# Reordered TensorE schedule for the windowed (gqa) attention rounds: scores and paired weighing moved to the head of each even step

A Trainium2 kernel in raw Bass, reviewed for correctness before it was run.

## The reference

~~~python
import jax, jax.numpy as jnp
from jax import lax
import numpy as np
import math
D_MODEL = 1024
BATCH = 1
SEQ = 1024
DEPTH = 2
GRID_W = 64
D_GROUP = 256
N_GROUPS = 4
D_MIX = N_GROUPS * D_GROUP
HEAD_DIM = 64
CONV_A_WIDTH = 31
CONV_B_WIDTH = 3
SWA_Q_HEADS = D_GROUP // HEAD_DIM
SWA_KV_HEADS = 2
SWA_WINDOW = 128
SWA_BLOCK = 128
NA_HEADS = D_GROUP // HEAD_DIM
NA_KH_MAX = 8
NA_KW = 16
ROPE_THETA = 10000.0
EPS = 1e-6
NEG_INF = -1e30
SPLIT_SIZES = (
    D_GROUP, D_GROUP, D_GROUP,
    D_GROUP, D_GROUP, D_GROUP, D_GROUP,
    SWA_Q_HEADS * HEAD_DIM, SWA_KV_HEADS * HEAD_DIM,
    SWA_KV_HEADS * HEAD_DIM, D_GROUP,
    NA_HEADS * HEAD_DIM, NA_HEADS * HEAD_DIM,
    NA_HEADS * HEAD_DIM, D_GROUP,
)
D_IN = sum(SPLIT_SIZES)
def rmsnorm(x, g):
    x32 = x.astype(jnp.float32)
    y = x32 * lax.rsqrt(jnp.mean(x32 * x32, axis=-1, keepdims=True) + EPS)
    return y.astype(x.dtype) * g
def layernorm(x, g, b):
    x32 = x.astype(jnp.float32)
    mu = jnp.mean(x32, axis=-1, keepdims=True)
    xc = x32 - mu
    y = xc * lax.rsqrt(jnp.mean(xc * xc, axis=-1, keepdims=True) + EPS)
    return y.astype(x.dtype) * g + b
def depthwise_conv(x, w):
    width, ch = w.shape
    pad = (width - 1) // 2
    return lax.conv_general_dilated(
        x, w[:, None, :], window_strides=(1,), padding=[(pad, pad)],
        dimension_numbers=("NWC", "WIO", "NWC"), feature_group_count=ch)
def rope(x, pos):
    d = x.shape[-1]
    inv_freq = ROPE_THETA ** (-jnp.arange(0, d, 2, dtype=jnp.float32) / d)
    ang = pos[:, None] * inv_freq[None, :]
    cos = jnp.cos(ang)[None, :, None, :].astype(x.dtype)
    sin = jnp.sin(ang)[None, :, None, :].astype(x.dtype)
    x1, x2 = x[..., : d // 2], x[..., d // 2:]
    return jnp.concatenate([x1 * cos - x2 * sin, x2 * cos + x1 * sin], axis=-1)
def conformer_conv(u, v, conv_w, conv_b, ln_g, ln_b):
    h = u * jax.nn.sigmoid(v)
    h = depthwise_conv(h, conv_w) + conv_b
    h = layernorm(h, ln_g, ln_b)
    return jax.nn.silu(h)
def short_gated_conv(bg, cg, xv, conv_w):
    return bg * depthwise_conv(cg * xv, conv_w)
def window_gqa(q, k, v, sink):
    b, s, hq, d = q.shape
    hkv = k.shape[2]
    g = hq // hkv
    nb = s // SWA_BLOCK
    pos = jnp.arange(s, dtype=jnp.float32)
    q = rope(q, pos)
    k = rope(k, pos)
    qb = q.reshape(b, nb, SWA_BLOCK, hkv, g, d)
    pad = ((0, 0), (SWA_BLOCK, SWA_BLOCK), (0, 0), (0, 0))
    kp = jnp.pad(k, pad).reshape(b, nb + 2, SWA_BLOCK, hkv, d)
    vp = jnp.pad(v, pad).reshape(b, nb + 2, SWA_BLOCK, hkv, d)
    kw = jnp.concatenate([kp[:, :-2], kp[:, 1:-1], kp[:, 2:]], axis=2)
    vw = jnp.concatenate([vp[:, :-2], vp[:, 1:-1], vp[:, 2:]], axis=2)
    scores = jnp.einsum("bnqhgd,bnkhd->bnhgqk", qb, kw).astype(jnp.float32) * (d ** -0.5)
    blk = jnp.arange(nb)[:, None, None]
    qpos = blk * SWA_BLOCK + jnp.arange(SWA_BLOCK)[None, :, None]
    kpos = (blk - 1) * SWA_BLOCK + jnp.arange(3 * SWA_BLOCK)[None, None, :]
    valid = (jnp.abs(kpos - qpos) <= SWA_WINDOW) & (kpos >= 0) & (kpos < s)
    scores = jnp.where(valid[None, :, None, None], scores, NEG_INF)
    sink_col = jnp.broadcast_to(sink.astype(jnp.float32).reshape(1, 1, hkv, g, 1, 1),
                                scores.shape[:-1] + (1,))
    p = jax.nn.softmax(jnp.concatenate([scores, sink_col], axis=-1), axis=-1)[..., :-1]
    o = jnp.einsum("bnhgqk,bnkhd->bnqhgd", p.astype(v.dtype), vw)
    return o.reshape(b, s, hq * d)
def neighborhood_attn(q, k, v, rpb):
    b, s, h, d = q.shape
    rows = s // GRID_W
    kh = min(NA_KH_MAX, rows)
    r = jnp.arange(rows)
    r0 = jnp.clip(r - kh // 2, 0, rows - kh)
    row_idx = r0[:, None] + jnp.arange(kh)[None, :]
    qg = q.reshape(b, rows, GRID_W, h, d)
    kg = jnp.take(k.reshape(b, rows, GRID_W, h, d), row_idx, axis=1)
    vg = jnp.take(v.reshape(b, rows, GRID_W, h, d), row_idx, axis=1)
    scores = jnp.einsum("brqhd,brikhd->brhqik", qg, kg).astype(jnp.float32) * (d ** -0.5)
    c = jnp.arange(GRID_W)
    c0 = jnp.clip(c - NA_KW // 2, 0, GRID_W - NA_KW)
    col_ok = (c[None, :] >= c0[:, None]) & (c[None, :] < c0[:, None] + NA_KW)
    dr = row_idx - r[:, None] + (NA_KH_MAX - 1)
    dc = jnp.clip(c[None, :] - c[:, None], -(NA_KW - 1), NA_KW - 1) + (NA_KW - 1)
    bias = jnp.take(rpb[:, dr], dc, axis=-1)
    bias = bias.transpose(1, 0, 3, 2, 4).astype(jnp.float32)
    scores = jnp.where(col_ok[:, None, :], scores + bias[None], NEG_INF)
    p = jax.nn.softmax(scores.reshape(b, rows, h, GRID_W, kh * GRID_W), axis=-1)
    p = p.reshape(scores.shape).astype(v.dtype)
    o = jnp.einsum("brhqik,brikhd->brqhd", p, vg)
    return o.reshape(b, s, h * d)
def hybrid_layer(x, norm_g, w_in, w_out, conv_a_w, conv_a_b, ln_a_g, ln_a_b,
                 conv_b_w, swa_sink, na_rpb):
    b, s, _ = x.shape
    h = rmsnorm(x, norm_g)
    proj = jnp.einsum("bsd,de->bse", h, w_in)
    split_points = np.cumsum(SPLIT_SIZES)[:-1].tolist()
    (a_u, a_v, a_z,
     b_b, b_c, b_x, b_z,
     c_q, c_k, c_v, c_z,
     d_q, d_k, d_v, d_z) = jnp.split(proj, split_points, axis=-1)
    y_a = conformer_conv(a_u, a_v, conv_a_w, conv_a_b, ln_a_g, ln_a_b) * jax.nn.silu(a_z)
    y_b = short_gated_conv(b_b, b_c, b_x, conv_b_w) * jax.nn.silu(b_z)
    y_c = window_gqa(c_q.reshape(b, s, SWA_Q_HEADS, HEAD_DIM),
                     c_k.reshape(b, s, SWA_KV_HEADS, HEAD_DIM),
                     c_v.reshape(b, s, SWA_KV_HEADS, HEAD_DIM), swa_sink) * jax.nn.silu(c_z)
    y_d = neighborhood_attn(d_q.reshape(b, s, NA_HEADS, HEAD_DIM),
                            d_k.reshape(b, s, NA_HEADS, HEAD_DIM),
                            d_v.reshape(b, s, NA_HEADS, HEAD_DIM), na_rpb) * jax.nn.silu(d_z)
    y = jnp.concatenate([y_a, y_b, y_c, y_d], axis=-1)
    return x + jnp.einsum("bse,ed->bsd", y, w_out)
def first_inputs(seed: int = 0) -> dict:
    key = jax.random.key(seed)
    ks = jax.random.split(key, 12)
    f32 = jnp.float32
    x = jax.random.normal(ks[0], (BATCH, SEQ, D_MODEL), f32)
    norm_g = 1.0 + 0.05 * jax.random.normal(ks[1], (DEPTH, D_MODEL), f32)
    w_in = jax.random.normal(ks[2], (DEPTH, D_MODEL, D_IN), f32) * D_MODEL ** -0.5
    w_out = jax.random.normal(ks[3], (DEPTH, D_MIX, D_MODEL), f32) * D_MIX ** -0.5
    conv_a_w = jax.random.normal(ks[4], (DEPTH, CONV_A_WIDTH, D_GROUP), f32) * CONV_A_WIDTH ** -0.5
    conv_a_b = 0.02 * jax.random.normal(ks[5], (DEPTH, D_GROUP), f32)
    ln_a_g = 1.0 + 0.05 * jax.random.normal(ks[6], (DEPTH, D_GROUP), f32)
    ln_a_b = 0.02 * jax.random.normal(ks[7], (DEPTH, D_GROUP), f32)
    conv_b_w = jax.random.normal(ks[8], (DEPTH, CONV_B_WIDTH, D_GROUP), f32) * CONV_B_WIDTH ** -0.5
    swa_sink = jax.random.normal(ks[9], (DEPTH, SWA_Q_HEADS), f32)
    na_rpb = 0.1 * jax.random.normal(ks[10], (DEPTH, NA_HEADS, 2 * NA_KH_MAX - 1, 2 * NA_KW - 1), f32)
    final_norm_g = 1.0 + 0.05 * jax.random.normal(ks[11], (D_MODEL,), f32)
    return {"x": x, "norm_g": norm_g, "w_in": w_in, "w_out": w_out,
            "conv_a_w": conv_a_w, "conv_a_b": conv_a_b, "ln_a_g": ln_a_g, "ln_a_b": ln_a_b,
            "conv_b_w": conv_b_w, "swa_sink": swa_sink, "na_rpb": na_rpb,
            "final_norm_g": final_norm_g}
def first_block(x, norm_g, w_in, w_out, conv_a_w, conv_a_b, ln_a_g, ln_a_b,
              conv_b_w, swa_sink, na_rpb, final_norm_g):
    for l in range(DEPTH):
        x = hybrid_layer(x, norm_g[l], w_in[l], w_out[l], conv_a_w[l], conv_a_b[l],
                         ln_a_g[l], ln_a_b[l], conv_b_w[l], swa_sink[l], na_rpb[l])
    return rmsnorm(x, final_norm_g)
RET_HEADS = 4
RET_QK_DIM = 64
RET_V_DIM = 128
RET_CHUNK = 128
DIFF_HEADS = 4
DIFF_HEAD_DIM = 64
DIFF_V_DIM = 2 * DIFF_HEAD_DIM
Q_BLOCK = 128
FFN_HIDDEN = ((int(math.ceil(8 * D_MODEL / 3)) + 255) // 256) * 256
NORM_EPS = 1e-6
RET_Q_W = RET_HEADS * RET_QK_DIM
RET_V_W = RET_HEADS * RET_V_DIM
DIFF_QK_W = DIFF_HEADS * 2 * DIFF_HEAD_DIM
DIFF_V_W = DIFF_HEADS * DIFF_V_DIM
IN_SPLITS = [RET_Q_W, RET_Q_W, RET_V_W, RET_V_W, DIFF_QK_W, DIFF_QK_W, DIFF_V_W]
IN_WIDTH = sum(IN_SPLITS)
MIX_WIDTH = RET_V_W + DIFF_V_W
def rmsnorm_2(x, g):
    xf = x.astype(jnp.float32)
    y = xf * lax.rsqrt(jnp.mean(xf * xf, axis=-1, keepdims=True) + NORM_EPS)
    return (y * g.astype(jnp.float32)).astype(x.dtype)
def retention_gammas():
    return 1.0 - jnp.exp2(-5.0 - jnp.arange(RET_HEADS, dtype=jnp.float32))
def retention_chunkwise(q, k, v):
    B, S, H, dk = q.shape
    dv = v.shape[-1]
    C = RET_CHUNK
    N = S // C
    dt = q.dtype
    log_g = jnp.log(retention_gammas())
    k = k * jnp.asarray(dk ** -0.5, dt)
    q = q.reshape(B, N, C, H, dk)
    k = k.reshape(B, N, C, H, dk)
    v = v.reshape(B, N, C, H, dv)
    idx = jnp.arange(C, dtype=jnp.float32)
    rel = idx[:, None] - idx[None, :]
    decay = jnp.where(rel[None] >= 0,
                      jnp.exp(jnp.maximum(rel, 0.0)[None] * log_g[:, None, None]),
                      0.0).astype(dt)
    s = jnp.einsum('bnchd,bnshd->bnhcs', q, k) * decay
    inner = jnp.einsum('bnhcs,bnshe->bnche', s, v)
    k_decay = jnp.exp((C - 1 - idx)[:, None] * log_g[None, :]).astype(dt)
    kv = jnp.einsum('bnshd,bnshe->nbhde', k * k_decay[:, :, None], v)
    g_chunk = jnp.exp(C * log_g).astype(dt)[None, :, None, None]
    def step(state, kv_n):
        return g_chunk * state + kv_n, state
    _, states = lax.scan(step, jnp.zeros((B, H, dk, dv), dt), kv)
    q_decay = jnp.exp((idx + 1.0)[:, None] * log_g[None, :]).astype(dt)
    cross = jnp.einsum('bnchd,nbhde->bnche', q * q_decay[:, :, None], states)
    return (inner + cross).reshape(B, S, H, dv)
def alibi_slopes(n):
    return jnp.exp2(-8.0 * jnp.arange(1, n + 1, dtype=jnp.float32) / n)
def diff_attention(q, k, v, lam):
    S = q.shape[1]
    d = q.shape[-1]
    scale = d ** -0.5
    slopes = alibi_slopes(q.shape[2])
    outs = []
    for i in range(S // Q_BLOCK):
        q0 = i * Q_BLOCK
        kend = q0 + Q_BLOCK
        qb = q[:, q0:kend]
        kb = k[:, :kend]
        vb = v[:, :kend]
        s = jnp.einsum('bqhjd,bkhjd->bhjqk', qb, kb).astype(jnp.float32) * scale
        dist = (q0 + jnp.arange(Q_BLOCK, dtype=jnp.float32))[:, None] - jnp.arange(kend, dtype=jnp.float32)[None, :]
        s = s - slopes[None, :, None, None, None] * dist
        s = jnp.where(dist >= 0, s, -jnp.inf)
        p = jax.nn.softmax(s, axis=-1)
        a = p[:, :, 0] - lam * p[:, :, 1]
        outs.append(jnp.einsum('bhqk,bkhe->bqhe', a.astype(vb.dtype), vb))
    return jnp.concatenate(outs, axis=1)
def second_inputs(seed: int = 0) -> dict:
    key = jax.random.key(seed)
    ks = jax.random.split(key, 16)
    f = jnp.float32
    def nrm(k, shape, scale):
        return jax.random.normal(k, shape, f) * scale
    def gain(k, shape):
        return 1.0 + 0.02 * jax.random.normal(k, shape, f)
    return {
        "x": jax.random.normal(ks[0], (BATCH, SEQ, D_MODEL), f),
        "attn_norm": gain(ks[1], (DEPTH, D_MODEL)),
        "w_in": nrm(ks[2], (DEPTH, D_MODEL, IN_WIDTH), D_MODEL ** -0.5),
        "ret_norm": gain(ks[3], (DEPTH, RET_V_DIM)),
        "lambda_q1": nrm(ks[4], (DEPTH, DIFF_HEAD_DIM), 0.1),
        "lambda_k1": nrm(ks[5], (DEPTH, DIFF_HEAD_DIM), 0.1),
        "lambda_q2": nrm(ks[6], (DEPTH, DIFF_HEAD_DIM), 0.1),
        "lambda_k2": nrm(ks[7], (DEPTH, DIFF_HEAD_DIM), 0.1),
        "diff_norm": gain(ks[8], (DEPTH, DIFF_V_DIM)),
        "w_out": nrm(ks[9], (DEPTH, MIX_WIDTH, D_MODEL), MIX_WIDTH ** -0.5),
        "ffn_norm": gain(ks[10], (DEPTH, D_MODEL)),
        "w_gate": nrm(ks[11], (DEPTH, D_MODEL, FFN_HIDDEN), D_MODEL ** -0.5),
        "w_up": nrm(ks[12], (DEPTH, D_MODEL, FFN_HIDDEN), D_MODEL ** -0.5),
        "w_down": nrm(ks[13], (DEPTH, FFN_HIDDEN, D_MODEL), FFN_HIDDEN ** -0.5),
        "final_norm": gain(ks[14], (D_MODEL,)),
    }
def second_block(x, attn_norm, w_in, ret_norm, lambda_q1, lambda_k1, lambda_q2, lambda_k2,
              diff_norm, w_out, ffn_norm, w_gate, w_up, w_down, final_norm):
    B, S, _ = x.shape
    offsets = np.cumsum(IN_SPLITS)[:-1].tolist()
    h = x
    for l in range(DEPTH):
        u = rmsnorm_2(h, attn_norm[l])
        proj = u @ w_in[l]
        rq, rk, rv, rg, dq, dk, dv = jnp.split(proj, offsets, axis=-1)
        ret = retention_chunkwise(rq.reshape(B, S, RET_HEADS, RET_QK_DIM),
                                  rk.reshape(B, S, RET_HEADS, RET_QK_DIM),
                                  rv.reshape(B, S, RET_HEADS, RET_V_DIM))
        ret = rmsnorm_2(ret, ret_norm[l]).reshape(B, S, RET_V_W)
        ret = jax.nn.silu(rg) * ret
        lam_init = 0.8 - 0.6 * math.exp(-0.3 * l)
        lam = (jnp.exp(jnp.sum(lambda_q1[l].astype(jnp.float32) * lambda_k1[l].astype(jnp.float32)))
               - jnp.exp(jnp.sum(lambda_q2[l].astype(jnp.float32) * lambda_k2[l].astype(jnp.float32)))
               + lam_init)
        dif = diff_attention(dq.reshape(B, S, DIFF_HEADS, 2, DIFF_HEAD_DIM),
                             dk.reshape(B, S, DIFF_HEADS, 2, DIFF_HEAD_DIM),
                             dv.reshape(B, S, DIFF_HEADS, DIFF_V_DIM), lam)
        dif = (rmsnorm_2(dif, diff_norm[l]) * (1.0 - lam_init)).reshape(B, S, DIFF_V_W)
        mix = jnp.concatenate([ret, dif], axis=-1)
        h = h + mix @ w_out[l]
        u = rmsnorm_2(h, ffn_norm[l])
        h = h + (jax.nn.silu(u @ w_gate[l]) * (u @ w_up[l])) @ w_down[l]
    return rmsnorm_2(h, final_norm)
def setup_inputs(seed=0):
    out = dict(first_inputs(seed))
    for name, value in second_inputs(seed + 1).items():
        if name != "x":
            out[name + "_2"] = value
    return out
def reference(
    x, norm_g, w_in, w_out, conv_a_w, conv_a_b, ln_a_g, ln_a_b, conv_b_w, swa_sink, na_rpb,
    final_norm_g, attn_norm_2, w_in_2, ret_norm_2, lambda_q1_2, lambda_k1_2, lambda_q2_2,
    lambda_k2_2, diff_norm_2, w_out_2, ffn_norm_2, w_gate_2, w_up_2, w_down_2, final_norm_2,
):
    x = first_block(
        x, norm_g, w_in, w_out, conv_a_w, conv_a_b, ln_a_g, ln_a_b, conv_b_w, swa_sink, na_rpb,
        final_norm_g,
    )
    return second_block(
        x, attn_norm_2, w_in_2, ret_norm_2, lambda_q1_2, lambda_k1_2, lambda_q2_2, lambda_k2_2,
        diff_norm_2, w_out_2, ffn_norm_2, w_gate_2, w_up_2, w_down_2, final_norm_2,
    )
_drawn_inputs = setup_inputs
def setup_inputs(seed=0):
    import zlib
    import numpy as np
    out = dict(_drawn_inputs(seed))
    spreads = {}
    factors = {'conv_a_b': 2.81,
     'ln_a_b': 5.202,
     'swa_sink': 8.0,
     'na_rpb': 5.578,
     'ret_norm_2': 5.15,
     'diff_norm_2': 3.987,
     'ffn_norm_2': 2.963,
     'final_norm_2': 2.85}
    for name, (base, spread) in spreads.items():
        noise = np.random.default_rng([zlib.crc32(name.encode()), seed]).standard_normal(out[name].shape)
        drawn = base * np.exp(spread * noise) if base else spread * noise
        out[name] = __import__('jax').numpy.asarray(drawn.astype(out[name].dtype))
    for name, factor in factors.items():
        out[name] = (out[name] * factor).astype(out[name].dtype)
    return out
~~~

## The kernel before

This version passed the check below.

Parts that the change does not touch are left out, as marked.

~~~python
from contextlib import ExitStack
import numpy as np
import concourse.bass as bass
from concourse import mybir
F32 = mybir.dt.float32
F32R = mybir.dt.float32r
I32 = mybir.dt.int32
ALU = mybir.AluOpType
ACT = mybir.ActivationFunctionType
P = 128
S = 1024
HALF = 512
D = 1024
KC = D // P
NB = S // P
DEPTH = 2
EPS = 1e-6
NEG = -1e30
HD = 64
SCALE = HD ** -0.5
FFN = 2816
HC = FFN // P
GROUPS = (4, 4, 3)
OUT_PAIRS = ((4, 5), (6, 7), (0, 1), (2, 3))
OUT_ORDER = (4, 5, 6, 7, 0, 1, 2, 3)
DOWN = len(GROUPS) * len(OUT_PAIRS)
NP = HC + DOWN
TAPS_A, TAPS_B = 31, 3
GRID_W, KH, KW = 64, 8, 16
ROWS = S // GRID_W
ND = 2 * KH - 1
SKEW = 2 * GRID_W
BEFORE = (28, 24)
BLOCKS = (28 + 2 * KC, 24 + 2 * KC)
W_BLOCKS = tuple(n - KC for n in BLOCKS)
N_W = DEPTH * sum(W_BLOCKS)
SLOTS = 23
BEFORE_FFN = 24 + KC
PAIRS_BEFORE = DEPTH * W_BLOCKS[0] // 2
C_NEXT = 0
C_CAW, C_CAB, C_LNG, C_LNB, C_CBW, C_SINK, C_POST = 8, 70, 72, 74, 76, 82, 86
W1 = 94
C_FN, C_RN, C_DN, C_NLAM = 8, 16, 17, 18
W2 = 19
O2 = DEPTH * W1
O_FIRST = O2 + DEPTH * W2
# ... lines 47 to 49 left out
NPAR = O_FIN2 + 8
GQA_ORDER = (0, 2, 1, 3)
def tiles_of_round(kind, n):
    if kind == "gqa":
        return range(max(0, n - 1), min(NB, n + 2))
    if kind == "na":
        if 2 <= n <= NB - 3:
            return range(n - 2, n + 3)
# ... lines 58 to 85 left out
STEPS = 4 * NB + 8
def heads_step(kind, n):
    return 4 * n + (9 if kind == "dif" else 7)
CUTS = {"gqa": tuple(STEPS * i // 10 for i in range(11)), "na": (0, 8, 16, 24, 33, STEPS), "dif": (0, 7, 14, 20, 34, STEPS)}
# ... lines 90 to 111 left out
KEPT = 2
POOL_SCALES = 2
LATE_SPLIT = 13
PRODUCTS = (("P1", "A11", "B11"), ("P5", "S1", "T1"), ("P6", "S2", "T2"), ("P2", "A12", "B21"),
            ("P7", "S3", "T3"), ("P3", "S4", "B22"), ("P4", "A22", "T4"))
X_HI = {"B11": (30, 31), "T1": (34, 35), "T2": (38, 39), "T3": (42, 43), "T4": (50, 19), "B21": (12, 13), "B22": (20, 21)}
X_LO = {"B11": (32, 33), "T1": (36, 37), "T2": (40, 41), "T3": (44, 45), "T4": (46, 47), "B21": (14, 15), "B22": (22, 23)}
RING = ((8, 9, 10, 11, 16, 17, 18), (0, 1, 3, 5, 2, 4, 6))
W_HI = {"A22": (0, 0), "A11": (0, 1), "A12": (1, 0), "S1": (2, 0), "S3": (2, 1), "S2": (3, 0), "S4": (3, 1)}
W_LO = {"A22": (4, 0), "A11": (4, 1), "A12": (1, 1), "S1": (5, 0), "S3": (5, 1), "S2": (6, 0), "S4": (6, 1)}
G_SLOT, T_SLOT = 48, 49
DOWN_RING = (RING[0], (48, 9, 10, 11, 49, 17, 18))
LAST_SLOTS = {"B11": (30, 31, 32), "T1": (34, 35, 36), "T2": (38, 39, 40), "B21": (33, 37, 41), "T3": (42, 43, 44),
              "B22": (45, 19, 51), "T4": (50, 46, 47)}
SQUARES = (None, 12, 13, 14, 15, 20, 21)
OPERANDS = tuple(x for _, _, x in PRODUCTS)
OP_SLOTS = ((7, T_SLOT), (3, 2))
KEPT_AT = {"B11": 0, "B21": 1, "B22": 2, "T1": 3, "T3": 4, "T2": 5, "T4": 6}
LAST_ORDER = (0, 4, 1, 5, 2, 6, 3, 7)
LO_ORDER = [("B11", 0), ("T1", 0)]
LO_ORDER += [step for i in range(3) for step in (("T3", i), ("T2", i), ("B11", i + 1), ("T1", i + 1))]
LO_ORDER += [("T3", 3), ("T2", 3)] + [(op, i) for op in ("B21", "B22", "T4") for i in range(4)]
HI_ORDER = [(op, i) for i in range(3) for op in ("B11", "T1", "T3", "T2")]
HI_ORDER += [("B11", 3), ("T1", 3), ("B21", 0), ("B21", 1), ("B21", 2), ("T3", 3), ("T2", 3), ("B21", 3)]
HI_ORDER += [(op, i) for op in ("B22", "T4") for i in range(4)]
SUM_ORDER = [(op, i) for i in range(4) for op in ("T1", "T3", "T2", "T4")]
# ... lines 138 to 161 left out
def build(nc, x_in, w_in, w_ffn, par_in, lam_in, rpb_in, c_ident, c_rope, c_gqa, c_na, c_ret, c_alibi, out):
    ctx = ExitStack()
    with ctx:
# ... lines 165 to 190 left out
        x_kept = nc.dram_tensor("x_kept", (P, KEPT, S), F32, kind="Internal").ap()
# ... lines 192 to 199 left out
        x_put_away = nc.dram_tensor("x_put_away", (KC, P, S), F32, kind="Internal").ap()
        bias_rows = nc.dram_tensor("bias_rows", (DEPTH, P, 4 * ND, GRID_W), F32, kind="Internal").ap()
        op_kept = nc.dram_tensor("op_kept", (DEPTH, len(KEPT_AT), HC // 2, P, HALF), F32, kind="Internal").ap()
# ... lines 203 to 211 left out
        ps = ctx.enter_context(nc.psum_tensor("ps", [P, 8, HALF], F32))
        sems = {}
        def signal(name, one=0, two=0, before=0, between=0):
            s = Signal(ctx.enter_context(nc.semaphore(name)), (one, two), before, between)
# ... lines 216 to 280 left out
        x_back = signal("x_back", 16)
        ag, an, ad = (attention_counts(k) for k in ("gqa", "na", "dif"))
        both = {k: ag[k] + an[k] for k in ag}
        scored = signal("scored", both["pieces"], ad["pieces"])
# ... lines 285 to 324 left out
        dve_own = ctx.enter_context(nc.semaphore("dve_own"))
        dve_step = ctx.enter_context(nc.semaphore("dve_step"))
        pool_own = ctx.enter_context(nc.semaphore("pool_own"))
        pool_half = ctx.enter_context(nc.semaphore("pool_half"))
        pool_step = ctx.enter_context(nc.semaphore("pool_step"))
        DIAG_REST = {21: 18, 16: 15, 14: 13}
        ACC, DIAG, DIAG_LN, SQ = 22, 21, 16, (18, 19)
        ACC_X, DIAG_X, FAC_X = 11, 14, 15
        def flat(tensor, first, count):
            return tensor[:, first:first + count, :].rearrange("p a n -> p (a n)")
        def exp_buffer(kind, m):
            if kind == "gqa":
                m %= 4
                return st[:, 16, 3 * P * m:3 * P * (m + 1)] if m < 2 else flat(st, 21, 2)[:, 3 * P * (m - 2):3 * P * (m - 1)]
            if kind == "na":
                return space_hi[:, m % 4, :]
            return space_hi[:, m % 8, :] if m % 8 < 4 else st[:, m % 4, :]
        def exp_buffers(kind):
            return 8 if kind == "dif" else 4
        def turned_buffer(kind, g):
            if kind == "gqa":
                g %= 3
                return flat(st, 21, 2)[:, 3 * P * (g + 2):3 * P * (g + 3)]
            if kind == "na":
                return st[:, (8, 9, 1, 2)[g % 8 // 2], (g % 2) * HALF:(g % 2 + 1) * HALF]
            return st[:, 8 + (g % 4) // 2, (g % 2) * HALF:(g % 2 + 1) * HALF]
# ... lines 351 to 361 left out
        K_HI_NA = (11, 16)
        DIF_K_HI = (14, 16, 17, 22)
# ... lines 364 to 372 left out
        def split_index(kind, n):
            return {"gqa": 1, "na": 1 + NB + 2}[kind] + n + 1
        def rv(n, t):
            return st[:, 14 + n // 2, (n % 2) * HALF + t * P:(n % 2) * HALF + (t + 1) * P]
# ... lines 377 to 671 left out
        def _(pe):
# ... lines 673 to 724 left out
                        for x, w in ((in_hi, w_hi), (in_hi, w_lo), (in_lo, w_hi)):
                            last = pe.matmul(out, x[:, k, tokens], w[:, 0:2, k * P:(k + 1) * P],
                                             start=(k == 0 and b % 2 == 0 and x is in_hi and w is w_hi), stop=(k == KC - 1 and x is in_lo),
                                             skip_group_check=True)
                    if k == 3:
                        for signal_read in read:
                            last.then_inc(signal_read.handle, 1)
                last.then_inc(done.handle, 2)
            def chunk_wait(stack, l, base, ready=lo_ready):
                return lambda k: pe.wait_ge(ready.handle, ready.at(stack, l, base + k + 1))
            def row_sums(tile, bank=4):
                for b in range(NB):
                    last = pe.matmul(ps[:, bank, b:b + 1], tile[:, b * P:(b + 1) * P], ones[:, 0:1], start=True, stop=True)
                last.then_inc(stat_ready.handle, 1)
            def rows_of_half(h):
                pe.wait_ge(half_summed.handle, 2 - h)
                for b in range(h * NB // 2, (h + 1) * NB // 2):
                    last = pe.matmul(ps[:, 7, b:b + 1], st[:, ACC, b * P:(b + 1) * P], ones[:, 0:1], start=True, stop=True)
                return last
            def spread(wait, diag=DIAG, to=(5, 6), half_wait=None):
                if half_wait:
                    pe.wait_ge(half_diag.handle, half_wait)
                pe.wait_ge(diag_ready.handle, wait)
                for slot in (diag, DIAG_REST[diag]):
                    for h in range(2):
                        last = pe.matmul(ps[:, to[h], :], ones_r[:, :], st_r[:, slot, h * HALF:(h + 1) * HALF],
                                         start=(slot == diag), stop=(slot != diag))
                last.then_inc(spread_ready.handle, 1)
            def turn_values(stack, l, k0, tile, banks=(4, 5)):
                for g in range(2):
                    if k0 + g >= 2:
                        pe.wait_ge(vt_taken.handle, vt_taken.at(stack, l, k0 + g - 1))
                    for b in range(4):
                        last = pe.transpose(ps[:, banks[g], b * P:(b + 1) * P],
                                            tile[:, (4 * g + b) * P:(4 * g + b + 1) * P], ident)
                    last.then_inc(vt_ready.handle, 1)
            def attention(stack, l, kind, p0, g0, r0, value, width):
                maps = 2 if kind == "dif" else 1
                units = [(n, t) for n in range(NB) for t in range(4)]
                state = {"p": 0, "g": 0, "free": None, "back": None}
                where = {}
                def scores(u, i):
                    n, t = units[u]
                    if kind == "dif":
                        if t == 0 and i == 0:
                            pe.wait_ge(dif_lo.handle, dif_lo.at(stack, l, 4 + n + 1))
                        q_hi, q_lo = dif_q_hi[:, n % 2, t, :], st_r[:, 4 + t, n * P:(n + 1) * P]
                        k_hi, k_lo = st_r[:, DIF_K_HI[t], :], st_r[:, 18 + t, :]
                        for piece in pieces_of(tiles_of_round(kind, n))[i:i + 1]:
                            cols, p = slice(piece[0] * P, (piece[-1] + 1) * P), state["p"]
                            if p == 2:
                                pe.wait_ge(taken.handle, taken.at(stack, l, 26))
                            if p >= 4:
                                pe.wait_ge(biased.handle, biased.at(stack, l, p0 + p - 2))
                            for q, k in ((q_hi, k_hi), (q_lo, k_hi), (q_hi, k_lo)):
                                for j in range(2):
                                    rows = slice(HD * j, HD * (j + 1))
                                    last = pe.matmul(ps[:, dif_bank(p + j), 0:len(piece) * P], q[rows, :], k[rows, cols],
                                                     start=(q is q_hi and k is k_hi), stop=(k is k_lo))
                                    if k is k_lo:
                                        last.then_inc(scored.handle, 1)
                            state["p"] += 2
                        return
                    if t == 0 and i == 0:
                        pe.wait_ge(qk_lo.handle, qk_lo.at(stack, l, split_index(kind, n)))
                    _, q_hi, q_lo = query_parts(kind, n)
                    c = t // 2
                    _, k_hi, k_lo = key_parts(kind, c)
                    for piece in pieces_of(tiles_of_round(kind, n))[i:i + 1]:
                        p = state["p"]
                        if state["back"]:
                            pe.wait_ge(mixed_out.handle, mixed_out.at(stack, l, state["back"]))
                            state["back"] = None
                        if p >= 2:
                            pe.wait_ge(biased.handle, biased.at(stack, l, p0 + p))
                        cols = slice(piece[0] * P, (piece[-1] + 1) * P)
                        for q, k in ((q_hi, k_hi), (q_lo, k_hi), (q_hi, k_lo)):
                            for j in range(2):
                                rows = slice(HD * j, HD * (j + 1))
                                last = pe.matmul(ps[:, 4 + j, 0:len(piece) * P], q[rows, c, :], k[rows, cols],
                                                 start=(q is q_hi and k is k_hi), stop=(k is k_lo))
                                if k is k_lo:
                                    last.then_inc(scored.handle, 1)
                        state["p"] += 2
                def bank_6_free():
                    if state["free"]:
                        ready, count = state["free"]
                        pe.wait_ge(ready.handle, ready.at(stack, l, count))
                def turn(u, i):
                    n, t = units[u]
                    tiles = tiles_of_round(kind, n)
                    groups = groups_of(tiles)
                    if i >= len(groups):
                        return
                    g = state["g"]
                    if i == 0:
                        if kind == "dif":
                            pe.wait_ge(mixed.handle, mixed.at(stack, l, u + 1))
                        else:
                            pe.wait_ge(expd.handle, expd.at(stack, l, (0 if kind == "gqa" else ag["maps"]) + u + 1))
                    bank_6_free()
                    e = exp_buffer(kind, maps * u)
                    for b, kt in enumerate(groups[i]):
                        c = (kt - tiles[0]) * P
                        last = pe.transpose(ps[:, 6, b * P:(b + 1) * P], e[:, c:c + P], ident)
                    last.then_inc(turned.handle, 1)
                    state["free"] = (turned_out, g0 + g + 1)
                    where.setdefault(u, []).append((g, groups[i]))
                    state["g"] += 1
                def weigh(u):
                    n, t = units[u]
                    tiles = tiles_of_round(kind, n)
                    if t == 0 and n >= 1:
                        pe.wait_ge(raw_heads.handle, raw_heads.at(stack, l, n))
                    for g, group in where[u]:
                        pe.wait_ge(turned_out.handle, turned_out.at(stack, l, g0 + g + 1))
                        for b, kt in enumerate(group):
                            last = pe.matmul(ps[:, 7, t * width:(t + 1) * width],
                                             turned_buffer(kind, g)[:, b * P:(b + 1) * P],
                                             value(t, kt), start=(kt == tiles[0]), stop=(kt == tiles[-1]))
                    if t == 3:
                        last.then_inc(weighted.handle, 1)
                def weigh_pair(u):
                    n, t = units[u]
                    tiles = tiles_of_round(kind, n)
                    if t == 0 and n >= 1:
                        pe.wait_ge(taken_out.handle, taken_out.at(stack, l, r0 + n))
                    place = {}
                    for v in (u, u + 1):
                        for g, group in where[v]:
                            place.update({(v, kt): (g, b) for b, kt in enumerate(group)})
                    g, _ = where[u + 1][-1]
                    pe.wait_ge(turned_out.handle, turned_out.at(stack, l, g0 + g + 1))
                    for kt in tiles:
                        for v in (u, u + 1):
                            g, b = place[v, kt]
                            rows = slice(HD * (v - u), HD * (v - u + 1))
                            last = pe.matmul(weighted_chunks()[rows, t // 2, :], value(t + v - u, kt),
                                             turned_buffer(kind, g)[:, b * P:(b + 1) * P],
                                             start=(kt == tiles[0]), stop=(kt == tiles[-1]))
                    if t == 2:
                        last.then_inc(weighted.handle, 1)
                def turn_back(n):
                    pe.wait_ge(headed.handle, headed.at(stack, l, r0 + n + 1))
                    if kind == "dif":
                        bank_6_free()
                        state["free"] = (mixed_out, r0 + n + 1)
                    else:
                        pe.wait_ge(biased.handle, biased.at(stack, l, p0 + state["p"]))
                        state["back"] = r0 + n + 1
                    for c in range(4 * width // P):
                        last = pe.transpose(ps[:, 6 if kind == "dif" else 4, c * P:(c + 1) * P],
                                            head_buffer(kind, n)[:, c * P:(c + 1) * P], ident)
                    last.then_inc(back.handle, 1)
                def step(u):
                    if 3 <= u < len(units) + 3:
                        turn(u - 3, 0)
                    if u < len(units) and kind == "dif":
                        scores(u, 0)
                        scores(u, 1)
                    for n in range(NB):
                        if u == heads_step(kind, n) + 2:
                            turn_back(n)
                    if kind != "dif":
                        if u % 2 and 5 <= u < len(units) + 5:
                            weigh_pair(u - 5)
                        if u < len(units):
                            scores(u - u % 2, u % 2)
                    elif 4 <= u < len(units) + 4:
                        weigh(u - 4)
                    if 3 <= u < len(units) + 3:
                        turn(u - 3, 1)
                return [lambda u=u: step(u) for u in range(STEPS)]
            for l in range(DEPTH):
                block_of = lambda n, **k: product(0, l, n, in_hi, in_lo, **k)
                def evacuated(n):
                    pe.wait_ge(taken.handle, taken.at(0, l, n))
                block_of(0, before_chunk=chunk_wait(0, l, -8))
                def sums():
                    pe.wait_ge(acc_ready.handle, acc_ready.at(0, l, 0))
                    row_sums(st[:, ACC, :])
                if l:
                    sums()
                block_of(1, between=[None, None if l else sums, None, lambda: spread(diag_ready.at(0, l, 1), to=(4, 5))])
                if l:
                    pe.wait_ge(acc_x_ready.handle, acc_x_ready.at(0, l, 0))
                block_of(2, free=0, bank=6)
                block_of(3)
                for n in (4, 5, 6):
                    block_of(n)
                evacuated(4)
                turn_values(0, l, 0, st[:, 8, :])
                block_of(7)
                pe.wait_ge(vt_taken.handle, vt_taken.at(0, l, 2))
                steps = attention(0, l, "gqa", 0, 0, 0,
                                  lambda t, kt: st[:, 18, kt * P + HD * (t % 2):kt * P + HD * (t % 2 + 1)], HD)
                block_of(8)
                for n in range(9, 19):
                    block_of(n, between=share("gqa", steps, n - 9))
                for n in range(19, 23):
                    block_of(n)
                pe.wait_ge(conv_ready.handle, conv_ready.at(0, l, 1))
                for h in range(2):
                    for c in range(2):
                        last = pe.matmul(ps[:, 4 + h, :], ones[:, :], st[:, 12 + c, h * HALF:(h + 1) * HALF],
                                         start=(c == 0), stop=(c == 1))
                last.then_inc(mean_ready.handle, 1)
                block_of(23)
                block_of(24)
                pe.wait_ge(lnsq_sum.handle, lnsq_sum.at(0, l, 1))
                row_sums(st[:, 14, :])
                pe.wait_ge(mixed_out.handle, mixed_out.at(0, l, NB))
                block_of(25, between=[None, lambda: spread(diag_ready.at(0, l, 2), DIAG_LN)])
                block_of(26)
                pe.wait_ge(fac_ready.handle, fac_ready.at(0, l, 2))
                block_of(27, between=[None, lambda: evacuated(27), lambda: turn_values(0, l, 2, st[:, 8, :])],
                         read=first_read, reads=(3,))
                def turn_last_values():
                    evacuated(28)
                    turn_values(0, l, 4, st[:, 9, :])
                wait = chunk_wait(0, l, 0)
                block_of(28, chunks=4, before_chunk=wait)
                block_of(29, chunks=4, between=[turn_last_values])
                pe.wait_ge(vt_taken.handle, vt_taken.at(0, l, 6))
                steps = attention(0, l, "na", ag["pieces"], ag["groups"], NB,
                                  lambda t, kt: st[:, 21 + kt // 4, (kt % 4) * 256 + t * HD:(kt % 4) * 256 + (t + 1) * HD],
                                  HD)
                for n in range(30, 35):
                    block_of(n, chunks=4, between=share("na", steps, n - 30))
                block_of(35, chunks=4)
                block_of(36, chunks=4, k0=4, before_chunk=chunk_wait(0, l, 4))
                for n in range(37, 44):
                    block_of(n, chunks=4, k0=4, read=tail_read, reads=range(3) if n == 43 else ())
            for l in range(DEPTH):
                def sums():
                    if l == 0:
                        pe.wait_ge(acc_x_ready.handle, DEPTH)
                        row_sums(st[:, ACC_X, :], 7)
                    pe.wait_ge(acc_ready.handle, acc_ready.at(1, l, 0))
                    row_sums(st[:, ACC, :])
                if l == 0:
                    product(1, 0, 0, in_hi, in_lo, before_chunk=chunk_wait(1, 0, -8), between=[None, None, None, sums])
                    product(1, 0, 1, in_hi, in_lo,
                            between=[None, None, None, lambda: spread(diag_ready.mid(1), to=(4, 5))])
                    product(1, 0, 2, in_hi, in_lo,
                            between=[None, lambda: spread(diag_ready.at(1, 0, 1), DIAG_X, to=(6, 7))])
                    product(1, 0, 3, in_hi, in_lo)
                    products(1, 0, 4, 6)
                else:
                    pe.wait_ge(x_added.handle, x_added.at(1, l - 1, 2 * DOWN - 1))
                    product(1, l, 0, in_hi, in_lo, before_chunk=chunk_wait(1, l, -8), order=OUT_ORDER)
                    sums()
                    pe.wait_ge(x_added.handle, x_added.at(1, l - 1, 2 * DOWN))
                    product(1, l, 1, in_hi, in_lo, between=[None, lambda: spread(diag_ready.at(1, l, 1))])
                    products(1, l, 2, 6)
                product(1, l, 6, in_hi, in_lo)
                product(1, l, 7, in_hi, in_lo, read=w_read, reads=(3,))
                def taken_of(n):
                    return lambda h: pe.wait_ge(taken.handle, taken.at(1, l, n + h))
                values(l, 8, 0, ((0, w_split, 9), (0, w_part, 1), (4, w_split, 10)), taken_of(7), read=[w_read])
                values(l, 10, 4, ((0, w_part, 3), (4, w_split, 12)), taken_of(8), read=[w_read])
                product(1, l, 12, in_hi, in_lo, ready=((0, w_part, 4), (4, w_split, 13)), free=10)
                def r_scores(n):
                    if n >= 1:
                        pe.wait_ge(r_decayed.handle, r_decayed.at(1, l, n))
                        pe.wait_ge(r_state.handle, r_state.at(1, l, n))
                    else:
                        pe.wait_ge(taken.handle, taken.at(1, l, 12))
                    for c in range(2):
                        pe.transpose(ps[:, 4, 256 + c * P:256 + (c + 1) * P], st[:, 12 + c, n * P:(n + 1) * P], ident)
                    for t in range(4):
                        b = HD * (t % 2)
                        last = pe.matmul(ps[:, 4 + t % 2, (t // 2) * P:(t // 2 + 1) * P], st[b:b + HD, 12 + t // 2, n * P:(n + 1) * P],
                                         st[b:b + HD, 10 + t // 2, n * P:(n + 1) * P], start=True, stop=True)
                    last.then_inc(r_scored.handle, 1)
                def r_sums(n):
                    pe.wait_ge(r_decayed.handle, r_decayed.at(1, l, n + 1))
                    if n >= 1:
                        pe.wait_ge(r_state.handle, r_state.at(1, l, n))
                        pe.wait_ge(r_headed.handle, r_headed.at(1, l, n))
                    for c in range(2):
                        pe.matmul(ps[:, 6, 2 * c * P:2 * (c + 1) * P], st[:, 22, 256 + c * P:256 + (c + 1) * P],
                                  state_of(n)[:, 2 * c * P:2 * (c + 1) * P],
                                  start=(c == 0), stop=False, skip_group_check=True)
                    for t in range(4):
                        last = pe.matmul(ps[:, 6, t * P:(t + 1) * P], st[:, 9, GQA_ORDER[t] * P:(GQA_ORDER[t] + 1) * P],
                                         rv(n, t), start=False, stop=(t == 3), skip_group_check=True)
                    if n < NB - 1:
                        for t in range(4):
                            b = HD * (t % 2)
                            last = pe.matmul(ps[b:b + HD, 5, 256 + (t // 2) * P:256 + (t // 2 + 1) * P],
                                             st[:, 22, t * HD:(t + 1) * HD], rv(n, t), start=True, stop=True)
                    last.then_inc(r_summed.handle, 1)
                def r_turn_back(n):
                    pe.wait_ge(r_headed.handle, r_headed.at(1, l, n + 1))
                    if n >= 1:
                        pe.wait_ge(r_out.handle, r_out.at(1, l, n))
                    for t in range(4):
                        last = pe.transpose(ps[:, 7, t * P:(t + 1) * P], half[:, t * P:(t + 1) * P], ident)
                    last.then_inc(r_back.handle, 1)
                for n in range(NB):
                    if n >= 1:
                        product(1, l, 12 + n, in_hi, in_lo, between=[lambda: r_sums(n - 1)], free=10 if n == 1 else None,
                                read=w_read, reads=(3,) if n == 7 else ())
                    r_scores(n)
                    if n >= 2:
                        r_turn_back(n - 2)
                def last_heads():
                    r_turn_back(NB - 2)
                values(l, 20, 0, ((0, w_split, 21), (0, w_part, 6), (4, w_split, 22)), taken_of(19), read=[w_read],
                       between=[lambda: r_sums(NB - 1), last_heads, lambda: r_turn_back(NB - 1)])
                def retention_out(h):
                    pe.wait_ge(r_out.handle, r_out.at(1, l, NB))
                values(l, 22, 4, ((0, w_part, 8), (4, w_split, 24)), retention_out, read=[w_read])
                product(1, l, 24, in_hi, in_lo, chunks=4, before_chunk=chunk_wait(1, l, 0), ready=((0, w_part, 9),), free=22, bank=2)
                product(1, l, 25, in_hi, in_lo, chunks=4, free=22, bank=0)
                pe.wait_ge(taken.handle, taken.at(1, l, 24))
                steps = attention(1, l, "dif", 0, 0, 0,
                                  lambda t, kt: st[:, 10 + kt // 2, (kt % 2) * HALF + t * P:(kt % 2) * HALF + (t + 1) * P], P)
# ... lines 1044 to 1106 left out
        def _(act):
# ... lines 1108 to 1157 left out
            def attention(stack, l, kind, p0, g0, r0):
# ... lines 1159 to 1199 left out
                def step(u):
                    if 3 <= u < len(units) + 3:
                        groups(u - 3, 0)
                    for n in range(NB):
                        if kind == "dif" and u == heads_step(kind, n) + 2:
                            act.wait_ge(back.handle, back.at(stack, l, n + 1))
                            act.activation(st[:, 4:8, n * P:(n + 1) * P], ps[:, 6, :].rearrange("p (c q) -> p c q", c=4),
                                           ACT.Identity, scale=cur[:, C_DN:C_DN + 1]).then_inc(mixed_out.handle, 1)
                    if kind == "na" and 2 <= u < len(units) + 2:
                        exps(u - 2)
                    if kind != "dif" and 3 <= u < len(units) + 3:
# ... lines 1211 to 1240 left out
            for l in range(DEPTH):
# ... lines 1242 to 1295 left out
                for c in range(2):
                    act.wait_ge(taken.handle, taken.at(0, l, 24 + c + 1))
                    key_hi(0, l, "na", c)
                act.wait_ge(conv_out.handle, conv_out.at(0, l, 2))
                act.dma_start(st[:, 10, 0:11 * GRID_W], c_na).then_inc(bias_in.handle, 16)
# ... lines 1301 to 1308 left out
                act.wait_ge(lo_ready.handle, lo_ready.at(0, l, 1))
                query_hi(0, l, "na", 0)
                query_hi(0, l, "na", 1)
                take_values(0, l, 4, lambda g: dv3(1, g))
                for work in attention(0, l, "na", ag["pieces"], ag["groups"], NB):
                    work()
                act.wait_ge(mixed_out.handle, mixed_out.at(0, l, 2 * NB))
# ... lines 1316 to 1566 left out
        def _(dve):
# ... lines 1568 to 1687 left out
            def attention(stack, l, kind, p0, g0, r0, bias, finish):
                maps = 2 if kind == "dif" else 1
                m0 = ag["maps"] if kind == "na" else 0
                width = P if kind == "dif" else HD
                units = [(n, t) for n in range(NB) for t in range(4)]
                state = {"p": 0}
                def scores(u, i):
                    n, t = units[u]
                    tiles = tiles_of_round(kind, n)
# ... lines 1697 to 1760 left out
                def step(u):
                    if kind == "dif" and 2 <= u < len(units) + 2:
                        mix(u - 2)
                    if u < len(units) and kind == "dif":
                        scores(u, 0)
                    for n in range(NB):
                        if finish and u == heads_step(kind, n) + 2:
# ... lines 1768 to 1772 left out
                        if finish and u == heads_step(kind, n) + 1:
                            dve.wait_ge(weighted.handle, weighted.at(stack, l, r0 + n + 1))
                            y = st[:, finish:finish + 2, n * P:(n + 1) * P]
                            dve.scalar_tensor_tensor(y, weighted_chunks(), 0.5, y, ALU.mult, ALU.mult
                                                     ).then_inc(taken_out.handle, 1)
                    if kind == "na" and heads_step(kind, 0) <= u <= heads_step(kind, NB - 1) and u % 4 == 3:
                        heads(u // 4 - 1)
                    if u < len(units) and kind != "dif":
                        scores(u - u % 2, u % 2)
                    if kind == "dif" and u == heads_step(kind, NB - 1):
                        rsqrt(stat[:, 0:4], root[:, 0:4], tmp[:, 0:4], (2,))
                    if u < len(units) and kind == "dif":
                        scores(u, 1)
                    if u % 4 == 2 and 2 <= u // 4 + 1 < NB:
                        if kind == "dif":
# ... lines 1788 to 1790 left out
                    for n in range(NB):
                        if kind == "dif" and n == NB - 1 and u == heads_step(kind, n) - 1:
                            head_root(n)
                        if kind != "na" and u == heads_step(kind, n):
                            heads(n)
                    if kind == "gqa" and u % 4 == 3 and u < len(units):
# ... lines 1797 to 1833 left out
            for l in range(DEPTH):
# ... lines 1835 to 1954 left out
                for c in range(2):
                    key_lo(0, l, "na", c, 1 + NB + c + 1)
                dve.wait_ge(conv_out.handle, conv_out.at(0, l, 2))
                split_lo(0, l, 0, lambda c: st[:, c, :], chunks=range(4))
                evacuate(0, l, 27, st[:, 9, :])
                query_lo(0, l, "na", 0)
                query_lo(0, l, "na", 1)
                dve.wait_ge(bias_in.handle, bias_in.at(0, l, 32))
                table = flat(st, 12, 4)[:, 0:4 * ND * GRID_W]
# ... lines 1964 to 1976 left out
                def na_bias(n, t):
                    if 2 <= n <= NB - 3:
                        return inner_h[:, t, :]
                    r = 2 * tiles_of_round("na", n)[0] - 2 * n + KH - 1
                    return table_h[:, t, r * GRID_W:(r + 8) * GRID_W]
                dve.tensor_tensor(inner_h, table_h[:, :, 3 * GRID_W:13 * GRID_W],
# ... lines 1983 to 1985 left out
                dve.wait_ge(bias_ready.handle, bias_ready.at(0, l, 1))
                steps = attention(0, l, "na", ag["pieces"], ag["groups"], NB, na_bias, 6)
                for c in range(2, KC - 1):
                    for work in share("na", steps, c - 2):
                        work()
                    if c == KC - KEPT:
# ... lines 1992 to 2324 left out
def constants():
# ... lines 2326 to 2329 left out
    rope = np.stack([np.tile(np.cos(ang), (4, 1)), np.tile(np.concatenate([-np.sin(ang), np.sin(ang)]), (2, 1))])
# ... lines 2331 to 2335 left out
    col = np.tile(np.where(col, 0.0, NEG / SCALE), (2, 1))
    row = np.arange(10)[None, :] - np.repeat(np.arange(2), GRID_W)[:, None]
    row = np.where((row >= 0) & (row < KH), 0.0, NEG / SCALE)
    na = np.concatenate([col, np.repeat(row, GRID_W, axis=1)], axis=1)
    lg = np.log(gammas())
    i = np.arange(P, dtype=f)
# ... lines 2342 to 2347 left out
    alibi = np.stack([np.where(r <= 0, 2.0 ** (-2.0 * (h + 1)) * r / SCALE, NEG / SCALE) for h in range(4)])
    return {"c_ident": eye, "c_rope": rope, "c_gqa": gqa, "c_na": na, "c_ret": ret, "c_alibi": alibi}
def columns(first, count):
    return [np.arange(first + P * c, first + P * (c + 1)) for c in range(count)]
# ... lines 2352 to 2412 left out
def kernel(**inputs):
# ... lines 2414 to 2430 left out
    args = {k: nc.dram_tensor(k, v.shape, F32, kind="ExternalInput").ap() for k, v in arrays.items()}
    out = nc.dram_tensor("out", (KC, P, S), F32, kind="ExternalOutput").ap()
# ... lines 2433 to 2436 left out
~~~

## The change

The PE side of the gqa attention issues the next pair's score matmuls at the start of each even step, ahead of the transposes of older exponentials, so the bias and exp work downstream can start sooner. The paired weighing that closes a round goes to the same place, six steps behind its units instead of five. The neighbourhood (na) attention keeps its old order, and the differential (dif) attention is meant to be untouched.

~~~diff
--- before.py
+++ after.py
@@ -876,17 +876,22 @@
                         last = pe.transpose(ps[:, 6 if kind == "dif" else 4, c * P:(c + 1) * P],
                                             head_buffer(kind, n)[:, c * P:(c + 1) * P], ident)
                     last.then_inc(back.handle, 1)
                 def step(u):
+                    if kind == "gqa" and u % 2 == 0:
+                        if 6 <= u < len(units) + 6:
+                            weigh_pair(u - 6)
+                        if u < len(units):
+                            scores(u, 0)
                     if 3 <= u < len(units) + 3:
                         turn(u - 3, 0)
                     if u < len(units) and kind == "dif":
                         scores(u, 0)
                         scores(u, 1)
                     for n in range(NB):
                         if u == heads_step(kind, n) + 2:
                             turn_back(n)
-                    if kind != "dif":
+                    if kind == "na":
                         if u % 2 and 5 <= u < len(units) + 5:
                             weigh_pair(u - 5)
                         if u < len(units):
                             scores(u - u % 2, u % 2)
~~~

## The check

The check is the build for the chip, then a run in the instruction-level simulator with its race detector on. The run must end, and the outputs must be finite and agree with the reference within bounds. The ways it can end:

A. it passes
B. a data race: two accesses to the same memory (SBUF, PSUM or DRAM) that nothing orders, a PSUM bank conflict among them
C. a semaphore race: a wait that different increments can meet, or an increment or clear that is not ordered with a wait and can change what the wait sees
D. deadlock or hang: instructions wait on each other for ever, whether the build finds the cycle, the simulator stops, or the run times out
E. NaN or inf turns up in an output or on the way
F. wrong values: finite, but they differ from the reference by more than the check allows
G. a read of memory that was never written or still holds another tile's data, or an access out of bounds
H. the build refuses the kernel: no space, an operand or instruction that the hardware rules do not allow, or a check of the builder such as low-precision accumulation
I. the chip stops the program with an error

## The review, before the run

**What the new head of `step` does for gqa.** `CUTS["gqa"]` cuts every 4 of the 40 steps.
- `pieces_of` is not shown. A gqa round has at most 3 tiles (384 columns), so one piece is expected and the old odd-step `scores(u - 1, 1)` did nothing.
- `weigh_pair(u - 6)` covers pairs 0 to 30 at steps 6 to 36. `where[v + 1]` is filled at step v+4. Safe.
- The turned ring has 3 buffers (`g %= 3`). `weigh_pair(v)` still precedes `turn(v + 3)`, which reuses buffer v%3. Safe.
- Banks 4 and 5: `scores` still waits for `biased` and, after `turn_back`, for `mixed_out`. Safe.
- Exp ring of 4: `scored` of pair w no longer implies `turn(w - 3)`, which reads the buffer unit w+1 overwrites. This needs an explicit VectorE wait on `turned`. `exp_buffers(kind)` suggests one, but those lines are not shown. Doubtful.
- VectorE waits for `weighted` at step 4n+8 before its own scores. PE issues `weigh_pair(4n+2)` before `scores(4n+8)`. This order adds no cycle.

**The place that deserves the least trust** is the changed condition lower down. `if kind != "dif":` became `if kind == "na":`, but its other arm is unchanged: `elif 4 <= u < len(units) + 4: weigh(u - 4)`. That arm used to mean dif. It now also runs for gqa at every step from 4 to 35, so gqa performs `weigh` as well as `weigh_pair`.

Trace for stack 0, layer 0:
- Steps 4 and 5: `weigh(0)` and `weigh(1)` write `ps[:, 7, 0:64]` and `ps[:, 7, 64:128]` in query-major layout. The shapes are legal (K=128, M=128, N=64).
- Step 6: `weigh_pair(0)` writes chunk 0 of `weighted_chunks()`. Its definition is not shown, but banks 4, 5 and 6 are taken, so bank 7 is the natural place. Then `weigh(2)` writes columns 128:192.
- Step 7: `weigh(3)` writes columns 192:256 and, since `t == 3`, executes `last.then_inc(weighted.handle, 1)`. `weighted` is now 1, although `weigh_pair(2)` has not been issued.
- VectorE step 8: `dve.wait_ge(weighted.handle, weighted.at(stack, l, r0 + n + 1))` with n=0 needs the first count. That early increment satisfies it, and VectorE reads both chunks.
- PE step 8: `weigh_pair(2)` writes chunk 1. Having t=2, it skips the `taken_out` wait and waits only for `turned_out`. Nothing places this write before or after the VectorE read.

That is an unordered PE write and VectorE read of the same bytes. The Trainium skill's PSUM page says such accesses to one bank and quadrant must be ordered by semaphore, or they collide. `weighted` would also gain two counts per round where the consumer expects one.

**A second fault follows in the same step.** PE step 8 ends with `weigh(4)`: n=1, t=0, so `pe.wait_ge(raw_heads.handle, raw_heads.at(stack, l, n))`. The gqa and na pair path uses `taken_out` instead, so `raw_heads` appears to be signalled only by the dif heads in stack 1. If so, nothing raises it in stack 0 and PE stops for good.

**Which comes first.** `weigh_pair(2)` is issued before that wait, and the VectorE read needs only the count from step 7. Both conflicting accesses therefore happen before every engine is blocked. A detector that reports at the access reports the race. If the VectorE read came late and the detector credited it with the second increment, the stall would be seen first.

**Other points.** Bank 7's columns 0:256 are all written before the read, so no uninitialised read appears. Both `weighted` increments come from PE in order, so a semaphore race is unlikely. The dif and na paths are unchanged. Numerics are moot: even without the stall, mixed layouts in bank 7 would give wrong heads.

Chances: A 2%, B 53%, C 3%, D 36%, E 1%, F 2%, G 1%, H 2%, I 0%.

Forecast: B.

## The result

The version failed with a data race.

~~~text
PsumBankConflict: PSUM bank conflict (core 0): DVE READ(ps) and the earlier PE WRITE(ps) both use PSUM bank 7, partitions 0-31, and nothing orders them: the earlier instruction is PE instruction #604 and engine DVE is only synchronized with PE instructions through #595. Two engines may not access one 2048-byte PSUM bank within the same 32-partition quadrant at the same time, reads included and whether or not their bytes overlap (here partitions 0-63 on PE and 0-127 on DVE): the bank is one single-ported RAM per partition and the hardware does not arbitrate. On trn2 the NEFF runs to completion and NRT reports TRAINIUM_NC_ERROR_TYPE_PSUM_COLLISION (NRT_EXEC_COMPLETED_WITH_ERR, code 1004), a colliding read can return corrupted data and a colliding Activation or DVE write is mostly dropped; measured for every pairing of a PE write, an Activation read or write and a DVE read or write in one block, clean across quadrants and across banks. Order the two with a semaphore wait, or put them on different banks. (neuron-cc's scheduler fences such pairs, in a pass concourse does not run; Tile serializes the accesses to each PSUM bank.)
Prior Instruction I-3414 :  PE Matmult out=[dt.float32@ps_set+3712:[[4096, 64], [1, 128]]] in=[dt.float32@st_55_set+23168:[[23552, 128], [1, 128]], dt.float32@st_55_set+18560:[[23552, 128], [1, 64]]] start_tensor_calc=False stop_tensor_calc=True tile_size=(128, 64) tile_position=(0, 0) 
Current Instruction I-25263 : DVE TensorScalarPtr wait:S[weighted]>=1 out=[dt.float32@st_55_set+4096:[[23552, 128], [1024, 2], [1, 128]]] in=[dt.float32@ps_set+3584:[[4096, 128], [1, 256]], 0.5, dt.float32@st_55_set+4096:[[23552, 128], [1024, 2], [1, 128]]] op0=AluOpType.mult reverse0=False op1=AluOpType.mult reverse1=False apply_transpose=False is_tensor_scalar_addr=False is_scalar_tensor_tensor=True is_tensor_tensor_scan=False negate_second_output=False  update:S[taken_out]++1
~~~

## The repair

A later version passed the same check. Against the failing version:

~~~diff
--- before.py
+++ after.py
@@ -889,19 +889,19 @@
                         scores(u, 1)
                     for n in range(NB):
                         if u == heads_step(kind, n) + 2:
                             turn_back(n)
                     if kind == "na":
                         if u % 2 and 5 <= u < len(units) + 5:
                             weigh_pair(u - 5)
                         if u < len(units):
                             scores(u - u % 2, u % 2)
-                    elif 4 <= u < len(units) + 4:
+                    elif kind == "dif" and 4 <= u < len(units) + 4:
                         weigh(u - 4)
                     if 3 <= u < len(units) + 3:
                         turn(u - 3, 1)
                 return [lambda u=u: step(u) for u in range(STEPS)]
             for l in range(DEPTH):
                 block_of = lambda n, **k: product(0, l, n, in_hi, in_lo, **k)
                 def evacuated(n):
                     pe.wait_ge(taken.handle, taken.at(0, l, n))
                 block_of(0, before_chunk=chunk_wait(0, l, -8))
~~~

## Why

**The fault.** In the PE `step`, the condition `if kind != "dif":` became `if kind == "na":`. Its other arm stayed `elif 4 <= u < len(units) + 4:` with `weigh(u - 4)`. Before the change only dif could reach that arm. After it gqa also falls through and runs `weigh`, in addition to the `weigh_pair(u - 6)` newly placed at the head of `step`.

**Two producers on one count.** `weigh` ends with `if t == 3:` and `last.then_inc(weighted.handle, 1)`. `weigh_pair` ends with `if t == 2:` and the same increment. VectorE expects one count per round: `dve.wait_ge(weighted.handle, weighted.at(stack, l, r0 + n + 1))`. Round 0 now runs on PE as follows:
- Step 6: `weigh_pair(0)` writes chunk 0, then `weigh(2)` writes bank 7 columns 128:192.
- Step 7: `weigh(3)` writes columns 192:256 and raises `weighted` to 1.
- Step 8: `weigh_pair(2)` writes chunk 1, then raises `weighted` a second time.

VectorE's read therefore passes on the count from step 7. It takes both chunks while the real chunk 1 comes from step 8, which that count does not cover.

**The message fits this.**
- The PE output starts at 3712 = 7·512 + 128, with 64 partitions and 128 columns. That is chunk 1, rows 0:64 of bank 7, so the first unit of a pair with t = 2.
- Its stationary operand starts at 18560 = 18·1024 + 128. That is slot 18 with kt = 1 and an even t.
- It has `start_tensor_calc=False stop_tensor_calc=True`, so kt = 1 is the round's last tile. Only n = 0 ends at tile 1. This is `weigh_pair(2)` of round 0.
- The VectorE instruction waits for `S[weighted]>=1`, reads 256 columns from 3584 (all of both chunks), and writes from 4096, which is slot 4 at n = 0.
- VectorE was synchronised through PE #595 and the write is #604, so the write lies past what the wait ordered.

**The repair.** Its one changed line, `elif kind == "dif" and 4 <= u < len(units) + 4:`, keeps `weigh` out of gqa. In gqa only `weigh_pair` then raises `weighted`, on the last matmul of the pair with t = 2, so the first count means chunk 1 is written. This cures the fault rather than silencing the check: the extra writes to bank 7 and the extra counts are gone. The run with it passed with the new head of `step` unchanged. The earlier scores and the lag of six are therefore not at fault in that run.

**More damage from the same arm, never reported.** At the end of step 8, `weigh(4)` would wait on `raw_heads` (n = 1, t = 0) and then write columns 0:64 of bank 7 with no wait for `taken_out`. Correcting the count alone would thus not have been enough (not run).

**Not settled.** The lines that raise `raw_heads` are left out, so whether PE would have stopped there is open. Which PE instruction #595 is cannot be read from the message. Nor does it show whether the last matmul of `weigh_pair(2)` had been issued when VectorE read.

## On a chip

It can do harm on a chip: the count does not cover the step-8 write, so VectorE can read chunk 1 before it holds the paired result. If the two accesses overlap in time, the Trainium skill's page "PSUM — Partial Sum Buffer" says the run completes with status 1004 and colliding reads mostly return wrong data; a PE stop at `raw_heads` would instead keep this run from completing. This rests on that page and the code; no chip run is shown.

## The review in hindsight

The review named the cause and chose the right letter. The deciding step was reading the arm below the changed condition: "That arm used to mean dif. It now also runs for gqa at every step from 4 to 35". It then counted `weighted` through steps 6 to 8 and found that `weigh(3)` supplies the count VectorE waits for while `weigh_pair(2)` is still to come. The message shows exactly that pair: round 0, chunk 1, a wait for 1.

It also guessed bank 7 for `weighted_chunks()` by elimination, and the printed operand at 3584 confirms it.

It weighed the race against the `raw_heads` stall by program order, placing the conflicting write ahead of that wait, and this settled B over D. The exp ring, which it marked doubtful because lines were not shown, did no harm in the repaired run, which keeps the new order. No real flaw in the reasoning.

## What to carry to other kernels

When a condition is narrowed, read its `elif` and `else` arms and list which cases now fall into them; here one case gained a second body that nobody had added. When a semaphore counts rounds, list every instruction that raises it for each kind and check that each count comes after the last write it stands for. An early extra count can let the consumer through before the real producer has finished writing, and within one PSUM bank and quadrant that can be a bank conflict.
